# Multi-head attention with additive bias over 32 heads

A Trainium2 kernel in Tile, and a series of changes to it. Each change is traced through the code, then its result is given.

A Python planner inside `tc.manual_schedule()` keeps a clock per engine and emits most instructions when its model says the inputs are ready. A slot is one 128-query chunk of one head: TensorE accumulates scores in one of three two-bank PSUM `places`, and either ScalarE (`exp`, into `E` tiles) or VectorE (the six steps of `d_steps`, through `dy` into `de` tiles) forms the exponentials. `av` multiplies them with V and a ones column into a PSUM bank of up to seven units, and `evac` divides by that column before the store. From pair 1 on, Q and K loads go through the GpSimd queue into `land` tiles, and VectorE copies and PE transposes turn them into operands. The framework orders tile accesses and reuses slots, but the order within each engine's queue is the planner's.

## The reference

~~~python
import numpy as np
def setup_inputs():
    batch, n_heads, seq_len, head_dim = 4, 8, 1024, 64
    return {
        "q": np.random.randn(batch, n_heads, seq_len, head_dim).astype(np.float32) * 0.1,
        "k": np.random.randn(batch, n_heads, seq_len, head_dim).astype(np.float32) * 0.1,
        "v": np.random.randn(batch, n_heads, seq_len, head_dim).astype(np.float32) * 0.1,
        "bias": np.random.randn(1, 1, seq_len, seq_len).astype(np.float32) * 0.1,
    }
def reference(q: np.ndarray, k: np.ndarray, v: np.ndarray, bias: np.ndarray) -> np.ndarray:
    head_dim = q.shape[-1]
    scale = 1.0 / np.sqrt(head_dim)
    scores = scale * np.matmul(q, k.transpose(0, 1, 3, 2))
    scores = scores + bias
    scores_max = np.max(scores, axis=-1, keepdims=True)
    attn = np.exp(scores - scores_max) / (np.sum(np.exp(scores - scores_max), axis=-1, keepdims=True) + 1e-8)
    return np.matmul(attn, v).astype(np.float32)
import numpy as _np_drawn
_drawn = setup_inputs
def setup_inputs():
    _np_drawn.random.seed(101306910)
    return _drawn()
~~~

## The kernel

This version passes the check below.

~~~python
from contextlib import ExitStack
import concourse.bass as bass
import concourse.tile as tile
from concourse import mybir
from concourse.masks import make_identity
from concourse._compat import with_exitstack
F32 = mybir.dt.float32
BF = mybir.dt.bfloat16
ACTF = mybir.ActivationFunctionType
ALU = mybir.AluOpType
I32, U16 = mybir.dt.int32, mybir.dt.uint16
@with_exitstack
def kernel_body(
    ctx: ExitStack,
    tc: tile.TileContext,
    q: bass.AP,
    k: bass.AP,
    v: bass.AP,
    bias: bass.AP,
    out: bass.AP,
):
    nc = tc.nc
    B, H, S, D = q.shape
    P = 128
    NCH = S // P
    D1 = D + 1
    NP = B * H // 2
    scale = 1.0 / (D ** 0.5)
    qf = q.rearrange("b (g t) (p c) d -> (b g) p t (c d)", t=2, p=P)
    kf = k.rearrange("b (g t) (p c) d -> (b g) p t (c d)", t=2, p=P)
    vf = v.rearrange("b (g t) (p c) d -> (b g) p t c d", t=2, p=P)
    of = out.rearrange("b h (p c) d -> p (b h) c d", p=P)
    bf_ = bias.rearrange("a b (p c) k -> p (a b c) k", p=P)
    GROUPS = (4, 6, 6)
    RING = 9
    NE = 9
    C0 = 3
    consts = ctx.enter_context(tc.tile_pool(name="consts", bufs=1))
    land = ctx.enter_context(tc.tile_pool(name="land", bufs=3))
    vland = ctx.enter_context(tc.tile_pool(name="vland", bufs=2))
    raw = ctx.enter_context(tc.tile_pool(name="raw", bufs=2))
    kq = ctx.enter_context(tc.tile_pool(name="kq", bufs=RING))
    ep = ctx.enter_context(tc.tile_pool(name="ep", bufs=NE))
    op = ctx.enter_context(tc.tile_pool(name="op", bufs=2))
    dp = ctx.enter_context(tc.tile_pool(name="dp", bufs=2))
    dy = ctx.enter_context(tc.tile_pool(name="dy", bufs=3))
    de = ctx.enter_context(tc.tile_pool(name="de", bufs=2))
    small = ctx.enter_context(tc.tile_pool(name="small", bufs=4))
    ps_s = ctx.enter_context(tc.tile_pool(name="ps_s", bufs=1, space=bass.MemoryType.PSUM))
    ps_x = ctx.enter_context(tc.tile_pool(name="ps_x", bufs=1, space=bass.MemoryType.PSUM))
    ident = consts.tile([P, P], BF)
    ident8 = consts.tile([P, P], BF)
    warm = consts.tile([P, 1], F32)
    sgn = consts.tile([P, 1], F32)
    qs = consts.tile([P, NCH, P], BF)
    qz = [consts.tile([P, NCH, P], BF, name=f"qz{x}") for x in range(2)]
    zeros = consts.tile([P, 512], BF)
    braw = consts.tile([P, NCH, S], BF)
    vall = consts.tile([P, 2 * NP, NCH, D1], BF)
    b0f = dp.tile([P, S], F32, name="df")
    q0f = dy.tile([P, S], I32, name="dy").bitcast(F32)[:, :2 * C0 * D].rearrange("p (t c d) -> p t c d", t=2, d=D)
    q0r = consts.tile([P, 2, NCH - C0, D], BF)
    k0f = dp.tile([P, S], F32, name="dt").rearrange("p (t c d) -> p t c d", t=2, d=D)
    places = [ps_s.tile([P, 2, 512], F32, name=f"pl{x}") for x in range(3)]
    slots = []
    batches = []
    first_pair, split_pair, group_of = set(), set(), {}
    pr0 = 0
    for g, n in enumerate(GROUPS):
        heads = list(range(2 * pr0, 2 * (pr0 + n)))
        rounds = []
        a = (len(heads) * 2 // 3 + 1) // 2 * 2
        tail = [(2, c, h, h == heads[a]) for c in (3, 4) for h in heads[a:]]
        assert len(tail) <= a
        middle = [[(0, 3, h, h == heads[0]), (1, 4, h, h == heads[0])] + tail[i:i + 1] for i, h in enumerate(heads[:a])]
        ends = [[[(x, c + x, h, h == heads[0] and (go or g == 0)) for x in range(3)] for h in heads]
                for go, c in enumerate((5, 0) if g % 2 else (0, 5))]
        rounds = ends[0] + middle + ends[1]
        first_pair.add(pr0)
        group_of[pr0] = g
        split_pair.add(heads[a] // 2)
        for i in range(0, len(rounds), 2):
            b = []
            for r in rounds[i:i + 2]:
                b += range(len(slots), len(slots) + len(r))
                slots += r
            batches.append(b)
        pr0 += n
    last = [s for s in batches[-1] if s >= len(slots) - len(rounds[-1])]
    batches[-1] = batches[-1][:-len(last)]
    batches.append(last)
    NS, NB = len(slots), len(batches)
    batch_of = {s: b for b, ss in enumerate(batches) for s in ss}
    assert sorted(x[1:3] for x in slots) == sorted((c, h) for c in range(NCH) for h in range(2 * NP))
    first_slot = {}
    last_slot = {}
    for s, x in enumerate(slots):
        first_slot.setdefault(x[2] // 2, s)
        last_slot[x[2] // 2] = s
    before = {}
    at_place = {}
    for s, x in enumerate(slots):
        before[s] = at_place.get(x[0])
        at_place[x[0]] = s
    dslots = set()
    may_d = [x[0] == 2 and 24 < s < NS - 18 and not any(y[3] for y in slots[s:s + 4]) for s, x in enumerate(slots)]
    raws, lands, arrs = {}, {}, {}
    def load_k(pr):
        lands[pr, 1] = t = land.tile([P, 2, NCH, D], BF, name="k16")
        nc.gpsimd.dma_start(out=t.rearrange("p t c d -> p t (c d)"), in_=kf[pr])
    def load_q(pr, cs):
        if pr == 0:
            lands[0, 0] = q0r
        elif (pr, 0) not in lands:
            lands[pr, 0] = land.tile([P, 2, NCH, D], BF, name="q16")
        to = lands[pr, 0] if pr == 0 else lands[pr, 0][:, :, cs, :]
        nc.gpsimd.dma_start(out=to.rearrange("p t c d -> p t (c d)"),
                            in_=qf[pr][:, :, cs.start * D:cs.stop * D])
    def side_by_side(pr, x, cs):
        n = cs.stop - cs.start
        raws[pr, x, cs.start] = t = raw.tile([P, NCH, 2, D], BF, name="qk"[x] + "r")
        nc.vector.tensor_copy(t[:, :n].rearrange("p c t d -> p t c d"), lands[pr, x][:] if pr == 0 else lands[pr, x][:, :, cs, :])
    def load_v(pr):
        if pr < GROUPS[0]:
            lands[pr, "v"] = vland.tile([P, 2, NCH, D], BF, name="v16")
            nc.gpsimd.dma_start(out=lands[pr, "v"].rearrange("p t c d -> p t (c d)"),
                                in_=vf[pr].rearrange("p t c d -> p t (c d)"))
            return
        for t in range(2):
            nc.gpsimd.dma_start(out=vall[:, 2 * pr + t, :, :D], in_=vf[pr, :, t])
    def arrays(pr):
        if pr not in arrs:
            t = {x: kq.tile([P, NCH, P], BF, name=x) for x in (("ko", "ke", "qo", "qe") if pr else ("ko", "qo"))}
            if pr in split_pair:
                t["qs"] = qs
            if pr in first_pair:
                t["qz"] = qz[group_of[pr] % 2]
            arrs[pr] = t
        return arrs[pr]
    def linked(pr):
        return pr + 1 < NP
    def transposes(pr, which, c0, n, tag, px=None, at=0, to=None):
        if px is None:
            px = ps_x.tile([P, n, P], BF, tag=tag, name="px")
        for c in range(at, to or n):
            nc.tensor.transpose(px[:, c, :], raws[pr, which, c0][:, c].rearrange("p t d -> p (t d)"), ident[:])
        return px
    def copy_out(pr, which, c0, n, px):
        t = arrays(pr)
        cs = slice(c0, c0 + n)
        if which:
            nc.vector.tensor_copy(t["ko"][:, cs, :], px[:])
        else:
            nc.vector.tensor_scalar(t["qo"][:, cs, :], px[:], sgn[:], None, op0=ALU.mult)
    def double(pr, which, c0, n, part, w):
        t = arrays(pr)
        cs = slice(c0, c0 + n)
        rows = slice(D, P) if part == 1 else slice(0, D)
        to = arrays(pr + 1) if part == 1 else t
        if which:
            w.tensor_copy(to["ke"][rows, cs, :], t["ko"][rows, cs, :])
        else:
            w.tensor_scalar(to[("qe", "qe", "qs", "qz")[part]][rows, cs, :], t["qo"][rows, cs, :], -1.0, 1.0,
                            op0=ALU.mult, op1=ALU.mult)
    def parts(pr, which):
        return ([0] if pr else []) + ([1] if linked(pr) else []) + (
            [] if which else [2] * (pr in split_pair) + [3] * (pr in first_pair))
    def operands(s):
        x, c, h, start = slots[s]
        pr = h // 2
        t = arrs[pr]
        if start:
            return t["ko"], t["qz"] if pr in first_pair else t["qs"]
        return (t["ko"], t["qo"]) if h % 2 else (t["ke"], t["qe"])
    def fill_half(s, b, what):
        x, c, h, start = slots[s]
        kk, qq = operands(s)
        for i in range(4):
            kc = 4 * b + i
            to = places[x][:, b, i * P:(i + 1) * P]
            if what == "b":
                nc.tensor.matmul(to, braw[:, c, :].rearrange("p (kp kc) -> p kc kp", kc=NCH)[:, kc, :], ident8[:],
                                 start=i == 0, stop=False, skip_group_check=True)
            else:
                nc.tensor.matmul(to, kk[:, kc, :], qq[:, c, :], start=False, stop=True, skip_group_check=True)
    def fill(s):
        for what in "bs" if slots[s][3] else "s":
            for b in range(2):
                fill_half(s, b, what)
    etile = {}
    def exp(s):
        etile[s] = ep.tile([P, NCH, P], BF, name="E")
        e = etile[s].rearrange("p (b c) q -> p b (c q)", b=2)
        n = 1 if s == 0 else 2
        for i in range(0, 2, n):
            nc.scalar.activation(e[:, i:i + n].rearrange("p b x -> p (b x)"),
                                 places[slots[s][0]][:, i:i + n].rearrange("p b x -> p (b x)"), ACTF.Exp, scale=scale)
    G, Q, V = 2.1636577, 0.079166021, 8.3923227
    LOG2E = 1.4426950408889634
    N = NCH * P
    def d_steps(s):
        t = {}
        w = nc.vector
        def fixed():
            t["y"] = dy.tile([P, N], I32, name="dy")
            t["lo"] = t["y"].bitcast(U16).rearrange("p (q w) -> p q w", w=2)[:, :, 0]
            w.tensor_scalar(t["y"][:], places[slots[s][0]].rearrange("p b x -> p (b x)"), scale * LOG2E * 65536.0,
                            127.0 * 65536.0, op0=ALU.mult, op1=ALU.add)
        def frac():
            t["f"] = dp.tile([P, N], F32, name="df")
            w.tensor_scalar(t["f"][:], t["lo"], G / 65536.0, None, op0=ALU.mult)
        def roots():
            t["t"] = dp.tile([P, N], F32, name="dt")
            w.scalar_tensor_tensor(t["t"][:], t["f"][:], -G, t["f"][:], op0=ALU.add, op1=ALU.mult)
        def rest():
            w.scalar_tensor_tensor(t["f"][:], t["t"][:], Q, t["f"][:], op0=ALU.mult, op1=ALU.add)
        def curve():
            w.scalar_tensor_tensor(t["t"][:], t["f"][:], V, t["t"][:], op0=ALU.add, op1=ALU.mult)
        def last():
            etile[s] = de.tile([P, NCH, P], BF, name="de")
            w.scalar_tensor_tensor(etile[s].bitcast(U16).rearrange("p c q -> p (c q)"), t["y"][:], 1.0 / 512.0, t["t"][:],
                                   op0=ALU.mult, op1=ALU.add)
        return [(1140, fixed), (605, frac), (1135, roots), (1135, rest), (1135, curve), (1135, last)]
    bank = {}
    def av(s, b, tag):
        if b not in bank:
            bank[b] = [ps_x.tile([P, 7, D1], F32, tag=tag, name="po"), []]
        po, units = bank[b]
        j = len(units)
        units.append(s)
        h = slots[s][2]
        for kc in range(NCH):
            nc.tensor.matmul(po[:, j, :], etile[s][:, kc, :], vall[:, h, kc, :], start=j == 0 and kc == 0,
                             stop=kc == NCH - 1, skip_group_check=True)
    def evac(b):
        po, units = bank[b]
        n = len(units)
        rs = small.tile([P, 7, 1], F32, name="rs")
        nc.vector.reciprocal(rs[:, :n, :], po[:, :n, D:D1])
        ob = op.tile([P, 7, D], F32, name="ob")
        nc.vector.tensor_tensor(ob[:, :n, :], po[:, :n, :D], rs[:, :n, :].to_broadcast([P, n, D]), op=ALU.mult)
        stores = []
        j = 0
        while j < n:
            x, c, h, start = slots[units[j]]
            i = j + 1
            while i < n and slots[units[i]][1:3] == (c + i - j, h):
                i += 1
            stores.append((of[:, h, c:c + i - j, :], ob[:, j:i, :]))
            j = i
        return stores
    with tc.manual_schedule():
        half = NCH // 2
        nc.sync.dma_start(out=q0f[:], in_=qf[0][:, :, :C0 * D].rearrange("p t (c d) -> p t c d", d=D))
        nc.scalar.dma_start(out=b0f[:], in_=bf_[:, 0, :])
        for i in range(2):
            nc.sync.dma_start(out=k0f[:, :, i * half:(i + 1) * half].rearrange("p t c d -> p t (c d)"),
                              in_=kf[0][:, :, i * half * D:(i + 1) * half * D])
        nc.vector.memset(zeros[:], 0.0)
        nc.vector.memset(warm[:], 0.0)
        nc.vector.memset(sgn[:D, :], -1.0)
        nc.vector.memset(sgn[D:, :], 1.0)
        nc.scalar.activation(warm[:], warm[:], ACTF.Exp)
        make_identity(nc, ident[:])
        nc.gpsimd.memset(qz[0][D:, :, :], 0.0)
        nc.gpsimd.memset(qs[D:, :, :], 0.0)
        first, rest = slice(0, C0), slice(C0, NCH)
        for c in (1, 2):
            nc.gpsimd.dma_start(out=braw[:, c, :], in_=bf_[:, c, :])
        load_k(1)
        load_q(1, first)
        load_v(0)
        load_k(2)
        load_q(2, first)
        load_v(1)
        load_k(3)
        load_q(3, first)
        nc.gpsimd.dma_start(out=braw[:, 3, :], in_=bf_[:, 3, :])
        for i in range(10):
            nc.tensor.matmul(places[2][:, 0, :], zeros[:, :P], zeros[:], start=True, stop=True)
        qr0 = raws[0, 0, 0] = consts.tile([P, C0, 2, D], BF, name="qr0")
        kr0 = [raw.tile([P, NCH, 2, D], BF, name="kr") for i in range(2)]
        raws[0, 1, 0], raws[0, 1, half] = kr0
        t0 = arrays(0)
        nc.vector.memset(vall[:, :, :, D:D1], 1.0)
        nc.vector.memset(qz[1][D:, :, :], 0.0)
        nc.vector.tensor_scalar(ident8[:], ident[:], 1.0 / scale, None, op0=ALU.mult)
        nc.vector.tensor_copy(qr0.rearrange("p c t d -> p t c d"), q0f[:])
        nc.vector.tensor_copy(kr0[0][:, :half].rearrange("p c t d -> p t c d"), k0f[:, :, :half])
        nc.scalar.copy(braw[:, 0, :], b0f[:])
        nc.scalar.copy(kr0[1][:, :half].rearrange("p c t d -> p t c d"), k0f[:, :, half:])
        pq = transposes(0, 0, 0, C0, "xa")
        pk = transposes(0, 1, 0, half, "xb")
        nc.vector.tensor_scalar(t0["qz"][:D, :C0, :], pq[:D], 1.0, None, op0=ALU.mult)
        copy_out(0, 1, 0, half, pk)
        copy_out(0, 0, 0, C0, pq)
        for i in range(2):
            fill_half(0, i, "b")
        fill_half(0, 0, "s")
        copy_out(0, 1, half, half, transposes(0, 1, half, half, "xb"))
        fill_half(0, 1, "s")
        double(0, 1, 0, NCH, 1, nc.vector)
        double(0, 0, 0, C0, 1, nc.vector)
        load_q(0, rest)
        load_v(2)
        load_q(3, rest)
        nc.gpsimd.dma_start(out=braw[:, 4, :], in_=bf_[:, 4, :])
        load_q(1, rest)
        load_q(2, rest)
        load_v(3)
        for c in range(5, NCH):
            nc.gpsimd.dma_start(out=braw[:, c, :], in_=bf_[:, c, :])
        FILL, AV = 450, 265
        L_PE, L_ACT, L_DVE = 205, 210, 140
        EXP = 906
        ISSUE, COPY = 70, 4000
        T0 = 7400.0
        bias_at = {0: T0, 1: 8300, 2: 9700, 3: 20800, 4: 25600, 5: 30500, 6: 32000, 7: 33500}
        land_at = {(1, 1, 0): 11300, (1, 0, 0): 12100, (2, 1, 0): 15200, (2, 0, 0): 15800, (3, 1, 0): 18700,
                   (3, 0, 0): 19300, (0, 0, C0): 21700, (3, 0, C0): 24200, (1, 0, C0): 26600, (2, 0, C0): 27600}
        v_at, vland_at = {}, {0: 13600, 1: 17200, 2: 23200, 3: 29200}
        t_dma = 33500
        t_pe, t_act, t_dve, t_pool = T0, T0, T0, T0 + 20000
        filled, used = {0: T0 + L_PE}, {}
        av_done = {}
        e_at = {}
        x_free = {"xa": T0, "xb": T0}
        ready = {("ko", 0): T0, ("qo", 0, 0): T0, ("qz", 0, 0): T0, ("qe1", 1, 0): T0 + 800, ("ke1", 1): T0 + 800}
        raw_at = {}
        q_items = [(p, 0, 0, C0) for p in range(1, GROUPS[0])] + [(p, 0, C0, NCH - C0) for p in (0, 3, 1, 2)]
        q_items += [(p, 0, 0, NCH) for p in range(GROUPS[0], NP)]
        k_items = [(p, 1, 0, NCH) for p in range(1, NP)]
        n1 = GROUPS[0] - 1
        pieces = [y for x in zip(k_items[:n1], q_items[:n1]) for y in x] + q_items[n1:n1 + GROUPS[0]]
        pieces += [y for x in zip(k_items[n1:], q_items[n1 + GROUPS[0]:]) for y in x]
        need_at = {}
        for p, which, c0, n in pieces:
            need_at[p, which, c0] = min(s for s, x in enumerate(slots) if x[2] // 2 == p and (c0 == 0 or x[1] >= c0))
        queue = {x: [s for s, y in enumerate(slots) if y[0] == x] for x in range(3)}
        queue[0].pop(0)
        next_fill, next_act = 1, 0
        avq = list(range(NS))
        acts = [0]
        dav = []
        dve_q = []
        b_tag = {}
        half_done = []
        waiting, free_lands, loads = [], set(), list(range(GROUPS[0], NP))
        sp_q, t_sp = [], T0
        AHEAD = 60
        DEP = 115
        ROOM = 5000
        MARGIN = 250
        WINDOW = 4
        def part(pr, c):
            return C0 if pr < GROUPS[0] and c >= C0 else 0
        def keys(s):
            x, c, h, start = slots[s]
            pr = h // 2
            if start:
                return [("ko", pr), ("qz" if pr in first_pair else "qs", pr, part(pr, c))]
            if h % 2:
                return [("ko", pr), ("qo", pr, part(pr, c))]
            return [("ke", pr), ("ke1", pr), ("qe", pr, part(pr, c)), ("qe1", pr, part(pr - 1, c))]
        def arrange(pr, which, c0, n):
            if (pr, which, c0) not in land_at:
                waiting.append((pr, which, c0, n))
                return
            urgent = need_at[pr, which, c0] - next_fill < 12
            cost = 90 + 40 * n
            def run(t2):
                side_by_side(pr, which, slice(c0, c0 + n))
                raw_at[pr, which, c0] = t2 + cost + L_DVE
                if which == 0 and c0 + n == NCH:
                    free_lands.add(pr)
                    while loads and loads[0] - 3 in free_lands:
                        load(loads.pop(0), t2)
            dve_q.append((land_at[pr, which, c0], 0 if urgent else 2, cost, run))
        def load(pr, t):
            load_k(pr)
            load_q(pr, slice(0, NCH))
            land_at[pr, 1, 0] = dma(pool(t, 750), 1800)
            land_at[pr, 0, 0] = dma(pool(t, 750), 1800)
            for p in [pr - 1] * (pr > GROUPS[0]) + [pr] * (pr + 1 == NP):
                load_v(p)
                v_at[p] = dma(pool(0, 1900), 4800)
            for x in [x for x in waiting if x[0] == pr]:
                waiting.remove(x)
                arrange(*x)
        def move_v(pr):
            def run(t2):
                nc.vector.tensor_copy(vall[:, 2 * pr:2 * pr + 2, :, :D], lands[pr, "v"][:])
                v_at[pr] = t2 + 340 + L_DVE
            dve_q.append((vland_at[pr], 0.3, 340, run))
        def dma(at, cost):
            nonlocal t_dma
            t_dma = max(t_dma, at) + cost
            return t_dma + 2500
        def doubles(pr, which, c0, n, t2, urgent):
            for x in parts(pr, which):
                key = (("ke", "ke1")[x], pr + (x == 1)) if which else (("qe", "qe1", "qs", "qz")[x], pr + (x == 1), c0)
                if which and pr >= GROUPS[0]:
                    sp_q.append((t2 + L_DVE, lambda t3, x=x, key=key: copy_k(pr, x, key, t3)))
                elif which or urgent:
                    cost = 90 + 38 * n
                    def run(t3, x=x, key=key, cost=cost):
                        double(pr, which, c0, n, x, nc.vector)
                        ready[key] = t3 + cost + L_DVE
                    dve_q.append((t2, 0.2 if urgent else 2, cost, run))
                else:
                    double(pr, which, c0, n, x, nc.gpsimd)
                    pool(t2)
                    ready[key] = pool(0, 125 * n + 100) + 300
        def copy_k(pr, x, key, t):
            rows = slice(D, P) if x else slice(0, D)
            nc.sync.dma_start(out=arrays(pr + x)["ke"][rows], in_=arrs[pr]["ko"][rows])
            ready[key] = t + COPY
        def get(key):
            return ready.get(key)
        def act_free(s=None):
            t = t_act
            for j in range(next_act, len(acts)):
                t = max(t, filled[acts[j]]) + EXP
                if acts[j] == s:
                    break
            return t
        def fill_ready(s):
            p = before[s]
            t = 0.0
            if p is not None:
                if p in used:
                    t = used[p]
                elif p in filled and p not in dslots:
                    t = act_free(p) + L_ACT
                else:
                    return None
            for key in keys(s):
                if get(key) is None:
                    return None
                t = max(t, get(key))
            if slots[s][3]:
                if slots[s][1] not in bias_at:
                    return None
                t = max(t, bias_at[slots[s][1]])
            return t
        def pe_cands():
            out = []
            for x in range(3):
                if not queue[x] or queue[x][0] > next_fill + WINDOW:
                    continue
                s = queue[x][0]
                r = fill_ready(s)
                if r is not None and (before[s] is None or before[s] in used):
                    cost = FILL * (2 if slots[s][3] else 1)
                    def do(t, s=s, x=x, cost=cost):
                        nonlocal next_fill
                        fill(s)
                        filled[s] = t + cost + L_PE
                        queue[x].pop(0)
                        next_fill = min([y[0] for y in queue.values() if y], default=NS)
                        if may_d[s] and backlog(t) < ROOM:
                            dslots.add(s)
                            avq.remove(s)
                            start_d(s)
                        else:
                            acts.append(s)
                    out.append((max(t_pe, r), cost, do, 0, s))
            if avq:
                s = avq[0]
                b = batch_of[s]
                if s in e_at and slots[s][2] // 2 in v_at:
                    r = max(e_at[s], v_at[slots[s][2] // 2])
                    tag = b_tag.get(b)
                    if tag is None:
                        f, tag = min((x_free[y], y) for y in x_free)
                        r = max(r, f)
                    if r < 1e11:
                        def do(t, s=s, b=b, tag=tag):
                            b_tag[b] = tag
                            x_free[tag] = 1e12
                            av(s, b, tag)
                            avq.pop(0)
                            av_done[s] = t + AV
                            rest = [y for y in avq if batch_of[y] == b]
                            if not rest:
                                while dav and dav[0][0] <= t + AV + 300 and len(bank[b][1]) < 7:
                                    y = dav.pop(0)[1]
                                    av(y, b, tag)
                                    t += AV
                                close(b, tag, t + AV + L_PE)
                        out.append((max(t_pe, r), AV, do, 1, 0))
            elif dav:
                r, s = dav[0]
                f, tag = min((x_free[y], y) for y in x_free)
                r = max(r, f)
                if r < 1e11:
                    def do(t, s=s, tag=tag):
                        dav.pop(0)
                        x_free[tag] = 1e12
                        av(s, NB + s, tag)
                        close(NB + s, tag, t + AV + L_PE)
                    out.append((max(t_pe, r), AV, do, 1, 0))
            if pieces:
                pr, which, c0, n = pieces[0]
                need = need_at[pr, which, c0]
                ring = pr + 1 - RING
                lag = len([s for s in avq[:NE] if s in e_at])
                if ((pr, which, c0) in raw_at and next_fill >= need - AHEAD and (ring < 0 or last_slot[ring] < next_fill)
                        and (lag < 6 or need - next_fill < 8 or half_done)):
                    f, tag = half_done[0] if half_done else min((x_free[y], y) for y in x_free)
                    r = max(f, raw_at[pr, which, c0])
                    to = n if half_done else (n + 1) // 2
                    cost = (n // 2 if half_done else to) * 56
                    urgent = need - next_fill < 12
                    if r < 1e11:
                        def begin(t, pr=pr, which=which, c0=c0, n=n, tag=tag, to=to):
                            px = transposes(pr, which, c0, n, tag, to=to)
                            x_free[tag] = 1e12
                            half_done[:] = [(t, tag), px, to]
                        def end(t, pr=pr, which=which, c0=c0, n=n, tag=tag, cost=cost):
                            pieces.pop(0)
                            px = transposes(pr, which, c0, n, tag, px=half_done[1], at=half_done[2])
                            half_done.clear()
                            items = k_items if which else q_items
                            i = items.index((pr, which, c0, n)) + 2
                            if i < len(items):
                                arrange(*items[i])
                            def run(t2):
                                copy_out(pr, which, c0, n, px)
                                done = t2 + 60 * n + 150
                                x_free[tag] = done + L_DVE
                                if which:
                                    ready["ko", pr] = done + L_DVE
                                else:
                                    ready["qo", pr, c0] = done + L_DVE
                                doubles(pr, which, c0, n, done, urgent)
                            dve_q.append((t + cost + L_PE, 0 if urgent else 2, 60 * n + 150, run))
                        out.append((max(t_pe, r), cost, end if half_done else begin, 2 if next_fill < need - 9 else 0.5, 0))
            return out
        def pool(at, cost=0):
            nonlocal t_pool
            t_pool = max(t_pool, at) + cost
            return t_pool
        def close(b, tag, t):
            units = bank[b][1]
            cost = 230 + 120 + 67 * len(units)
            def run(t2):
                for to, of_ in evac(b):
                    sp_q.append((t2 + cost + L_DVE, lambda t3, to=to, of_=of_: nc.sync.dma_start(out=to, in_=of_)))
                x_free[tag] = t2 + cost + L_DVE
            dve_q.append((t, 1, cost, run))
        chains, d_wait = [], []
        def backlog(t):
            x = max(0, t_dve - t) + sum(y[2] for y in dve_q if y[0] < t + 3000 and y[1] < 3)
            return x + sum(sum(y[0] for y in c) for c in chains) / 2 + sum(sum(y[0] for y in c[1:]) for r, s, c in d_wait) / 2
        def start_d(s):
            steps = d_steps(s)
            def first(t):
                steps[0][1]()
                used[s] = t + steps[0][0] + L_DVE
                d_wait.append((t + steps[0][0] + DEP, s, steps))
                next_chain(t)
            dve_q.append((filled[s], 0.5, steps[0][0], first))
        def next_chain(t):
            if d_wait and len(chains) < 2:
                r, s, steps = d_wait.pop(0)
                chains.append(steps[1:])
                step(s, chains[-1], max(r, t))
        def step(s, left, t):
            cost = left[0][0]
            def run(t2):
                left.pop(0)[1]()
                if left:
                    step(s, left, t2 + cost + DEP)
                    return
                dav.append((t2 + cost + L_DVE, s))
                chains[:] = [x for x in chains if x is not left]
                next_chain(t2 + cost)
            dve_q.append((t, 3, cost, run))
        def pe_pick():
            c = pe_cands()
            if not c:
                return None
            fills = [x for x in c if x[3] == 0]
            others = [x for x in c if x[3] != 0]
            now = [x for x in fills if x[0] <= t_pe]
            if now:
                return min(now, key=lambda x: x[4])
            limit = 1e12
            r = [y for y in (fill_ready(z[0]) for z in queue.values() if z and z[0] <= next_fill + WINDOW) if y is not None]
            if r:
                limit = max(min(r), act_free() - FILL - L_PE - MARGIN)
            ok = [x for x in others if x[0] + x[1] <= limit]
            return min(ok + fills, key=lambda x: (x[0], x[3])) if ok + fills else None
        def dve_pick():
            if not dve_q:
                return None
            best = min(dve_q, key=lambda x: (max(x[0], t_dve), x[1]))
            start = max(best[0], t_dve)
            if best[1] >= 3:
                soon = [x for x in dve_q if x[1] < 3 and x[0] < start + 350]
                if soon:
                    best = min(soon, key=lambda x: (x[0], x[1]))
            return best
        for pr in range(GROUPS[0]):
            move_v(pr)
        for x in k_items[:2] + q_items[:2]:
            arrange(*x)
        while next_fill < NS or next_act < len(acts) or avq or dav or dve_q or sp_q:
            c = []
            if next_act < len(acts):
                s = acts[next_act]
                if next_act < NE or acts[next_act - NE] in av_done:
                    r = max(t_act, filled[s], av_done[acts[next_act - NE]] if next_act >= NE else 0)
                    c.append((r, 0))
            d = dve_pick()
            if d:
                c.append((max(t_dve, d[0]), 1))
            p = pe_pick()
            if p:
                c.append((p[0], 2))
            if sp_q:
                o = min(sp_q, key=lambda x: x[0])
                c.append((max(t_sp, o[0]), 3))
            if not c:
                p = min(pe_cands(), key=lambda x: x[0])
                c.append((p[0], 2))
            t, who = min(c)
            if who == 0:
                s = acts[next_act]
                exp(s)
                t_act = t + EXP
                next_act += 1
                used[s] = e_at[s] = t_act + L_ACT
            elif who == 1:
                dve_q.remove(d)
                t_dve = t + d[2]
                d[3](t)
            elif who == 3:
                sp_q.remove(o)
                t_sp = t + ISSUE
                o[1](t)
            else:
                t_pe = t + p[1]
                p[2](t)
_INS = ['q', 'k', 'v', 'bias']
_OUTS = [((4, 8, 1024, 64), 'float32')]
def kernel(**inputs):
    import numpy as _np
    import concourse.bacc as _bacc
    import concourse.tile as _tile
    from concourse import mybir as _mybir
    from concourse.bass_utils import run_bass_kernel_spmd as _run
    nc = _bacc.Bacc("TRN2", target_bir_lowering=False, num_devices=1)
    arrays, args = {}, []
    for name in _INS:
        a = _np.ascontiguousarray(inputs[name])
        if a.dtype.kind in "iu":
            a = a.astype(_np.int64)
        arrays[f"in_{name}_dram"] = a
        args.append(nc.dram_tensor(f"in_{name}_dram", a.shape, _mybir.dt.from_np(a.dtype), kind="ExternalInput").ap())
    for i, (shape, dtype) in enumerate(_OUTS):
        dt = _mybir.dt.from_np(_np.dtype(dtype))
        args.append(nc.dram_tensor(f"out_{i}_dram", shape, dt, kind="ExternalOutput").ap())
    with _tile.TileContext(nc) as tc:
        kernel_body(tc, *args)
    r = _run(nc, [arrays], core_ids=[0])
    got = tuple(r.results[0][f"out_{i}_dram"] for i in range(len(_OUTS)))
    return got[0]
~~~

## The check

Each version is built for the chip and then run in the instruction-level simulator with its race detector on. The run must end, and the outputs must be finite and agree with the reference within bounds. A version can fail by a data race (a PSUM bank conflict among them), a semaphore race, a deadlock, NaN or inf, wrong values, a read of memory that it has not written, or a refusal by the build. The simulator fills memory that was never written with NaN and refuses most reads of bytes that still belong to an earlier tile. Tile gives a tile its slot at its first write; tiles of one tag take their slots in the order in which the code first writes them, while other ready work may be reordered; a deadlock over slots is found when the kernel is built.

## Change 1, to the kernel above

~~~diff
--- before.py
+++ after.py
@@ -188,13 +188,12 @@
             for b in range(2):
                 fill_half(s, b, what)
     etile = {}
-    def exp(s):
-        etile[s] = ep.tile([P, NCH, P], BF, name="E")
+    def exp(s, i=0, n=2):
+        if i == 0:
+            etile[s] = ep.tile([P, NCH, P], BF, name="E")
         e = etile[s].rearrange("p (b c) q -> p b (c q)", b=2)
-        n = 1 if s == 0 else 2
-        for i in range(0, 2, n):
-            nc.scalar.activation(e[:, i:i + n].rearrange("p b x -> p (b x)"),
-                                 places[slots[s][0]][:, i:i + n].rearrange("p b x -> p (b x)"), ACTF.Exp, scale=scale)
+        nc.scalar.activation(e[:, i:i + n].rearrange("p b x -> p (b x)"),
+                             places[slots[s][0]][:, i:i + n].rearrange("p b x -> p (b x)"), ACTF.Exp, scale=scale)
     G, Q, V = 2.1636577, 0.079166021, 8.3923227
     LOG2E = 1.4426950408889634
     N = NCH * P
@@ -291,14 +290,18 @@
         nc.scalar.copy(kr0[1][:, :half].rearrange("p c t d -> p t c d"), k0f[:, :, half:])
         pq = transposes(0, 0, 0, C0, "xa")
         pk = transposes(0, 1, 0, half, "xb")
+        pk2 = places[2].bitcast(BF)[:, 1, :half * P].rearrange("p (c x) -> p c x", x=P)
         nc.vector.tensor_scalar(t0["qz"][:D, :C0, :], pq[:D], 1.0, None, op0=ALU.mult)
         copy_out(0, 1, 0, half, pk)
-        copy_out(0, 0, 0, C0, pq)
         for i in range(2):
             fill_half(0, i, "b")
+        transposes(0, 1, half, half, None, px=pk2)
+        copy_out(0, 1, half, half, pk2)
+        copy_out(0, 0, 0, C0, pq)
         fill_half(0, 0, "s")
-        copy_out(0, 1, half, half, transposes(0, 1, half, half, "xb"))
+        exp(0, 0, 1)
         fill_half(0, 1, "s")
+        exp(0, 1, 1)
         double(0, 1, 0, NCH, 1, nc.vector)
         double(0, 0, 0, C0, 1, nc.vector)
         load_q(0, rest)
@@ -310,7 +313,7 @@
         load_v(3)
         for c in range(5, NCH):
             nc.gpsimd.dma_start(out=braw[:, c, :], in_=bf_[:, c, :])
-        FILL, AV = 450, 265
+        FILL, BIAS, AV = 452, 500, 274
         L_PE, L_ACT, L_DVE = 205, 210, 140
         EXP = 906
         ISSUE, COPY = 70, 4000
@@ -349,7 +352,7 @@
         sp_q, t_sp = [], T0
         AHEAD = 60
         DEP = 115
-        ROOM = 5000
+        ROOM = 10000
         MARGIN = 250
         WINDOW = 4
         def part(pr, c):
~~~

The change emits slot 0's `exp` by halves in the prologue, transposes the second K half into bank 1 of `places[2]`, adjusts cost constants, and raises `ROOM` to 10000. Two things are to be checked: whether `pk2` is copied out before slot 2's fill overwrites it, and whether no `fixed()` needs a fourth `dy` tile before the `last()` that frees the oldest is emitted.

`copy_out(0, 1, half, half, pk2)` is emitted in the prologue, directly after the four transposes into bank 1 of `places[2]`. Slot 2 is filled only by the planner's loop, and the tracked read makes that fill wait. This place holds.

A `dy` tile lives from `fixed()` to `last()`; the five steps after `fixed()` cost 605 + 4 × 1135 = 5145. `chains` takes two slots, and a third sits in `d_wait` with its tile held. `backlog` halves these costs, so three untouched slots count 7717 and `ROOM = 10000` still admits a fourth. From slot 45 to slot 96 every third slot is on place 2 with `may_d` true, one per round of 3 × 452 + 3 × 274 = 2178.

Take four in a row, A to D. D's `fixed()` is due 6534 after A's. Before A's `last()` the Vector engine owes three `fixed()` calls (3420) and four steps of A (4010), 7430 in all, and steps rank 3 against 0.5. D's `fixed()` is emitted while A, B and C hold all three slots. Inside `tc.manual_schedule()` VectorE's instructions keep the order in which they are emitted, so each freeing `last()` stands behind the instruction waiting for it.

Verdict: it deadlocks.

Result: the version deadlocked.

~~~text
DeadlockException: Deadlock detected!
Tile k16_1736 (needed by I-1737, InstDMACopy from kernel.py::110) is waiting for a slot of tag 'k16' (without tag= or offset=, a tile's tag is its name) of pool 'land' (bufs=3); all of that tag's slots are held by k16_1112, k16_714, k16_995.
Tile dy_1308 (needed by I-1309, InstTensorScalarPtr from kernel.py::206) is waiting for a slot of tag 'dy' (without tag= or offset=, a tile's tag is its name) of pool 'dy' (bufs=3); all of that tag's slots are held by dy_1068, dy_1229, dy_1268.
If the tiles on a line above must be live at the same time, raise bufs= for their tag or give some of them another tag.
  line 668, in kernel: with _tile.TileContext(nc) as tc:
~~~

## Change 2, to the kernel above

~~~diff
--- before.py
+++ after.py
@@ -188,13 +188,12 @@
             for b in range(2):
                 fill_half(s, b, what)
     etile = {}
-    def exp(s):
-        etile[s] = ep.tile([P, NCH, P], BF, name="E")
+    def exp(s, i=0, n=2):
+        if i == 0:
+            etile[s] = ep.tile([P, NCH, P], BF, name="E")
         e = etile[s].rearrange("p (b c) q -> p b (c q)", b=2)
-        n = 1 if s == 0 else 2
-        for i in range(0, 2, n):
-            nc.scalar.activation(e[:, i:i + n].rearrange("p b x -> p (b x)"),
-                                 places[slots[s][0]][:, i:i + n].rearrange("p b x -> p (b x)"), ACTF.Exp, scale=scale)
+        nc.scalar.activation(e[:, i:i + n].rearrange("p b x -> p (b x)"),
+                             places[slots[s][0]][:, i:i + n].rearrange("p b x -> p (b x)"), ACTF.Exp, scale=scale)
     G, Q, V = 2.1636577, 0.079166021, 8.3923227
     LOG2E = 1.4426950408889634
     N = NCH * P
@@ -291,14 +290,18 @@
         nc.scalar.copy(kr0[1][:, :half].rearrange("p c t d -> p t c d"), k0f[:, :, half:])
         pq = transposes(0, 0, 0, C0, "xa")
         pk = transposes(0, 1, 0, half, "xb")
+        pk2 = places[2].bitcast(BF)[:, 1, :half * P].rearrange("p (c x) -> p c x", x=P)
         nc.vector.tensor_scalar(t0["qz"][:D, :C0, :], pq[:D], 1.0, None, op0=ALU.mult)
         copy_out(0, 1, 0, half, pk)
-        copy_out(0, 0, 0, C0, pq)
         for i in range(2):
             fill_half(0, i, "b")
+        transposes(0, 1, half, half, None, px=pk2)
+        copy_out(0, 1, half, half, pk2)
+        copy_out(0, 0, 0, C0, pq)
         fill_half(0, 0, "s")
-        copy_out(0, 1, half, half, transposes(0, 1, half, half, "xb"))
+        exp(0, 0, 1)
         fill_half(0, 1, "s")
+        exp(0, 1, 1)
         double(0, 1, 0, NCH, 1, nc.vector)
         double(0, 0, 0, C0, 1, nc.vector)
         load_q(0, rest)
~~~

The change lets `exp` run on one half of a slot, emits both halves for slot 0 in the prologue, and transposes the second K half into `places[2]`. Two things are to be checked: whether the main loop's own `exp(0)` still finds slot 0's scores in `places[0]` and a free `E` slot, and whether `pk2` is read by `copy_out` before slot 2's fill overwrites it.

`acts` still begins with slot 0, so the loop emits `exp(0)` with `n=2`. Only there are `used[0]` and `e_at[0]` set; `pe_cands` offers place 0's next slot only if `before[s] in used`, and `av` needs `e_at`. The prologue's halves each follow their bank's `fill_half` and write only `E`, so `places[0]` keeps its scores. The prologue's `E` tile has no reader and is free after its second half. The tenth tile, for `acts[8]`, can take its slot; from then on `acts[next_act - NE] in av_done` has the `av` that frees the slot, that of the tile nine before, emitted ahead of the write. No planner number changes, so the loop's order stays.

`pk2` covers 1024 bytes of bank 1 of `places[2]`; the warm-up matmuls used bank 0. The four transposes and `copy_out(0, 1, half, half, pk2)` are emitted before the loop that fills slot 2, and the tracked read holds that fill back. Slot 2 has `start` set: by the Trainium skill's PSUM page, its first matmul in each bank clears the written bits, so no transposed K is added in.

Verdict: it passes the check.

Result: the version passed the check.

## Change 3, to the kernel above

~~~diff
--- before.py
+++ after.py
@@ -349,7 +349,7 @@
         sp_q, t_sp = [], T0
         AHEAD = 60
         DEP = 115
-        ROOM = 5000
+        ROOM = 10000
         MARGIN = 250
         WINDOW = 4
         def part(pr, c):
~~~

The change raises `ROOM` from 5000 to 10000, so slots are handed to the Vector exponential at a larger `backlog`. Two things are to be checked: whether every third `de` tile is first written after the `av` matmuls of the tile two before it are emitted, and whether every fourth `dy` tile is first written by `fixed()` after the `last()` of the tile three before it.

A `de` tile is first written by `last()`, the sixth step. `chains` holds two slots, so a third `last()` starts at least 605 + 4 × 1135 = 5145 after the first, which is that `last()` and a waiting slot's other four steps, while batches close every two rounds and emit the ready `av` calls in `dav`, up to seven units a bank. What decides is `dy`, written by the first step.

Slots 45, 48, up to 96 are all on place 2 with `may_d` true, one per round of 3 × 450 + 3 × 265 = 2145. Leave evacuations and operand copies aside and let A's `fixed()` start at 0. B's runs at 2145, C's at 4420 behind A's `roots`, and C goes to `d_wait`. D's fill starts at 5780, when `backlog` is 385 + (3405 + 4540) / 2 + 2572 = 6930, below 10000, so D is admitted.

D's `fixed()` is ready at 6435, and the `soon` rule puts it before A's `rest`, which could start at 6165. A still owes `rest`, `curve` and `last()`; B and C owe more. Three `dy` slots are held and D needs a fourth. Inside `tc.manual_schedule()` VectorE's instructions keep the order in which the planner emits them, so all three `last()` calls stand behind D's `fixed()`, which waits for one of them.

Verdict: it deadlocks.

Result: the version deadlocked.

~~~text
DeadlockException: Deadlock detected!
Tile k16_1607 (needed by I-1608, InstDMACopy from kernel.py::110) is waiting for a slot of tag 'k16' (without tag= or offset=, a tile's tag is its name) of pool 'land' (bufs=3); all of that tag's slots are held by k16_1004, k16_1104, k16_723.
Tile dy_1340 (needed by I-1341, InstTensorScalarPtr from kernel.py::207) is waiting for a slot of tag 'dy' (without tag= or offset=, a tile's tag is its name) of pool 'dy' (bufs=3); all of that tag's slots are held by dy_1038, dy_1219, dy_1275.
If the tiles on a line above must be live at the same time, raise bufs= for their tag or give some of them another tag.
  line 665, in kernel: with _tile.TileContext(nc) as tc:
~~~
